# Two-layer mixing and attention trunk with gated feed-forward layers

A Trainium2 kernel in Tile, and a series of changes to it. Each change is traced through the code, then its result is given.

The kernel runs a convolution and pooling mixer, a gated FFN, an eight-pair attention layer, a second FFN and a final normalization over 256 tokens of 1024 features. Weight blocks arrive by DMA a few blocks ahead in the order of `blocks`; ScalarE and VectorE cut each into a float32r high part and a remainder, and TensorE sums high-high, high-low and low-high products in PSUM. Two PSUM pools of four one-bank slots, `psA` and `psB`, alternate between input products and output accumulators, which hold two feature chunks per bank (four, for half the tokens, in `TokenAcc`). `manual_schedule` keeps TensorE in code order, and Tile generates the semaphores between engines and the waits for tile slots. The T5 bias rows and forget-gate sums pass through DRAM tiles, which `pair_bias` reads back with hand-built access patterns.

## The inputs

The reference program's inputs, by name, type and shape:

~~~text
x: float32 [1, 256, 1024]
mix_norm_g: float32 [2, 1024]
ffn_norm_g: float32 [2, 1024]
final_norm_g: float32 [1024]
ev_w_in: float32 [1, 1024, 2048]
ev_conv_w: float32 [1, 3, 512]
ev_pool_w: float32 [1, 4, 128, 128]
ev_pool_scale: float32 [1, 512]
ev_w_out: float32 [1, 1024, 1024]
od_w_in: float32 [1, 1024, 3080]
od_b_f: float32 [1, 8]
od_w_out: float32 [1, 1024, 1024]
rel_bias: float32 [32, 8]
ffn_w_in: float32 [2, 1024, 5632]
ffn_conv_w: float32 [2, 3, 2816]
ffn_conv_b: float32 [2, 2816]
ffn_w_out: float32 [2, 2816, 1024]
~~~

## The kernel

This version passes the check below.

~~~python
import math
from contextlib import ExitStack
import numpy as np
import concourse.bass as bass
import concourse.tile as tile
from concourse import mybir
from concourse.masks import make_identity
from concourse._compat import with_exitstack
F32 = mybir.dt.float32
F32R = mybir.dt.float32r
AF = mybir.ActivationFunctionType
ALU = mybir.AluOpType
PSUM = bass.MemoryType.PSUM
DRAM = bass.MemoryType.DRAM
P = 128
T = 256
D = 1024
NK = D // P
DFF = 2816
NF = DFF // P
NG = 4
GROUPS = (0, 2, 3, 1)
WINDOWS = (2, 4, 8, 16)
PAD = 16
NH = 8
NPAIR = 8
HD = 64
EPS = 1e-6
BIG = 1e30
LAG = 4
PRIO = 200
ORDERED = {mybir.EngineType.PE}
WARM = 4
BLK = 1024
STAGED = 8
SPLIT = 7
LOOK = 6
TAIL = 3
LEAD = 8
FIRST = LEAD + T + 512
V_MIX, V_FFN, V_FIN, V_EC, V_PS, V_FC, V_FB = 0, 16, 32, 40, 52, 56, 188
V_N = 232
@with_exitstack
def trunk(ctx, tc, a, out):
    nc = tc.nc
    pool = lambda name, bufs, **k: ctx.enter_context(tc.tile_pool(name=name, bufs=bufs, **k))
    ctx.enter_context(tc.manual_schedule(engines=ORDERED))
    const = pool("const", 1)
    stg = pool("stg", STAGED)
    wgt = pool("wgt", SPLIT)
    hgp = pool("hgp", 1)
    nrm = pool("nrm", 2)
    drp = pool("drp", 1, space=DRAM)
    psA = pool("psA", 4, space=PSUM)
    psB = pool("psB", 4, space=PSUM)
    order = [4, 5, 6, 7, 0, 1, 2, 3]
    ffn_steps = []
    for f in range(NF):
        ffn_steps.append(("in", f))
        if f >= LAG:
            ffn_steps.append(("out", f - LAG))
    last_steps = ffn_steps + [("out", f) for f in range(NF - LAG, NF - TAIL)]
    ffn_steps += [("out", f) for f in range(NF - LAG, NF - 2)]
    blocks = []
    def block(key, src):
        blocks.append((key, src))
    def even_in_blocks(j, kinds="xy"):
        for kind in kinds:
            for q in range(2):
                block(("e" + kind, j, q), a["ev_in"][GROUPS[j], "xy".index(kind), :, q * BLK:(q + 1) * BLK])
    def even_out_block(j):
        block(("eo", j), a["ev_out"][GROUPS[j % NG] + j // NG * NG])
    even_in_blocks(1)
    even_in_blocks(2)
    even_out_block(0)
    even_in_blocks(3, "x")
    even_out_block(NG)
    even_in_blocks(3, "y")
    for j in range(1, NG):
        even_out_block(j)
        even_out_block(j + NG)
    def ffn_blocks(l):
        steps, n = ((ffn_steps, 2), (last_steps, TAIL))[l]
        for kind, f in steps:
            if kind == "in":
                block(("fu", l, f), a["ff_in"][l, f, :, :BLK])
                block(("fg", l, f), a["ff_in"][l, f, :, BLK:])
            else:
                block(("fo", l, f), a["ff_out"][l, f])
        for f in range(NF - n, NF):
            block(("fo", l, f), a["ff_out"][l, f])
    ffn_blocks(0)
    def value_blocks(n):
        for q in range(4):
            block(("v", n, q), a["od_v"][n, :, q * BLK:(q + 1) * BLK])
    def query_key_blocks(p):
        block(("q", p), a["od_qk"][p, :, :BLK])
        block(("k", p), a["od_qk"][p, :, BLK:])
    value_blocks(0)
    query_key_blocks(order[0])
    value_blocks(1)
    for p in order[1:]:
        query_key_blocks(p)
    for p in order:
        block(("oo", p), a["od_out"][p])
    ffn_blocks(1)
    done = {}
    state = {"next": 0, "used": -1}
    def block_tiles(i):
        return (stg.tile([P, BLK], F32, tag="st", name=f"st{i}"),
                wgt.tile([P, BLK], F32R, tag="hi", name=f"hi{i}"),
                wgt.tile([P, BLK], F32R, tag="lo", name=f"lo{i}"))
    def cut(st, hi, lo, s, e):
        nc.scalar.copy(hi[:, s:e], st[:, s:e])
        nc.vector.tensor_sub(lo[:, s:e], st[:, s:e], hi.bitcast(F32)[:, s:e])
    def emit_block(i):
        key, src = blocks[i]
        st, hi, lo = block_tiles(i)
        piece = 512 if i < 2 else BLK
        for s in range(0, BLK, piece):
            nc.sync.dma_start(st[:, s:s + piece], src[:, s:s + piece])
            cut(st, hi, lo, s, s + piece)
        done[key] = (hi, lo)
    def small_block(pool_, src, name):
        cols = src.shape[-1]
        st = pool_.tile([P, cols], F32, name=name + "s")
        hi = pool_.tile([P, cols], F32R, name=name + "h")
        lo = pool_.tile([P, cols], F32R, name=name + "l")
        nc.sync.dma_start(st, src)
        cut(st, hi, lo, 0, cols)
        return hi, lo
    def ahead(n=LOOK):
        while state["next"] < min(state["used"] + 1 + n, len(blocks)):
            emit_block(state["next"])
            state["next"] += 1
    def weights(key):
        state["used"] = max(state["used"], place[key])
        ahead(0)
        return done.pop(key)
    place = {b[0]: i for i, b in enumerate(blocks)}
    dummy = const.tile([P, T], F32, name="dummy")
    nc.vector.memset(dummy, 0.0)
    pw_ = psA.tile([P, 512], F32, tag="ps", name="pwarm")
    for _ in range(WARM):
        nc.tensor.matmul(pw_[:, :T], dummy[:, :P], dummy, start=True, stop=True)
    vec = const.tile([P, V_N], F32, name="vec")
    ident = const.tile([P, P], F32, name="ident")
    make_identity(nc, ident)
    ones = const.tile([P, 1], F32, name="ones")
    nc.vector.memset(ones, 1.0)
    mhalf = const.tile([P, 2], F32, name="mhalf")
    nc.vector.memset(mhalf, -0.5)
    h = const.tile([P, NK, T], F32, name="h")
    def col(i):
        return vec[:, i:i + 1]
    def new_hg():
        t = hgp.tile([P, NK, 2, T], F32R, tag="hg", name="hg")
        return t[:, :, 0, :], t[:, :, 1, :], t
    def scaled_h(hg, b, g0):
        for k in (2 * b, 2 * b + 1):
            scaled_chunk(hg, k, g0)
    def scaled_chunk(hg, k, g0):
        g = col(g0 + k)
        nc.scalar.activation(hg[0][:, k, :], h[:, k, :], AF.Copy, scale=g)
        nc.vector.scalar_tensor_tensor(hg[1][:, k, :], h[:, k, :], g, hg[0].bitcast(F32)[:, k, :],
                                       op0=ALU.mult, op1=ALU.subtract)
    hg = new_hg()
    warm = const.tile([P, 1], F32, name="warm")
    nc.scalar.activation(warm, ones, AF.Square)
    class Stats:
        def __init__(self):
            self.sum = None
        def feed(self, b, h=h):
            sq = nrm.tile([P, 2, T], F32, tag="sq", name="sq")
            nc.scalar.activation(sq, h[:, 2 * b:2 * b + 2, :], AF.Square)
            if self.sum is None:
                self.sum = sq
            else:
                s = nrm.tile([P, 2, T], F32, tag="sqs", name="sqs")
                nc.gpsimd.tensor_add(s, self.sum, sq)
                self.sum = s
        def columns(self, ps):
            tot = nrm.tile([P, T], F32, tag="tot", name="tot", bufs=1)
            nc.gpsimd.tensor_add(tot, self.sum[:, 0, :], self.sum[:, 1, :])
            self.p = ps.tile([P, 512], F32, tag="ps", name="pst")
            for i in range(2):
                nc.tensor.matmul(self.p[:, i:i + 1], tot[:, i * P:(i + 1) * P], ones, start=True, stop=True)
            self.rcol = rstd(self.p)
            return self.rcol
        def rows(self):
            for i in range(2):
                nc.tensor.transpose(self.p[:, 256 + i * P:256 + (i + 1) * P],
                                    self.rcol[:, i:i + 1].to_broadcast([P, P]), ident)
            rrow = nrm.tile([P, T], F32, tag="rrow", name="rrow")
            nc.scalar.copy(rrow, self.p[:, 256:512])
            return rrow
    def rstd(p):
        var = nrm.tile([P, 2], F32, tag="var", name="var")
        nc.vector.tensor_scalar(var, p[:, 0:2], 1.0 / D, EPS, op0=ALU.mult, op1=ALU.add)
        rcol = nrm.tile([P, 2], F32, tag="rcol", name="rcol")
        nc.gpsimd.tensor_tensor(rcol, var, mhalf, op=ALU.pow)
        return rcol
    fs = ExitStack()
    fst = fs.enter_context(tc.tile_pool(name="fst", bufs=1))
    first = fst.tile([P, NK, FIRST], F32, name="first")
    w0h, w0l = ([wgt.tile([P, 2, 512], F32R, tag=t, name=f"{t}{m}_0") for m in range(4)] for t in ("hi", "lo"))
    x0 = first[:, :, LEAD:LEAD + T]
    w0 = first[:, :, LEAD + T:]
    resid = {"t": x0}
    rc = const.tile([P, PAD], F32, name="rc")
    for k in range(NK):
        for s, e in ((0, LEAD + T), (LEAD + T, FIRST)) if k == 0 else ((0, FIRST),):
            nc.sync.dma_start(first[:, k, s:e], a["first"][k, :, s:e])
    st = Stats()
    with tc.manual_schedule(engines={mybir.EngineType.Activation, mybir.EngineType.DVE}):
        for k in range(NK):
            g = first[:, k, 0:1]
            nc.scalar.activation(hg[0][:, k, :], x0[:, k, :], AF.Copy, scale=g)
            wh, wl = (t[k // 2][:, k % 2, :] for t in (w0h, w0l))
            if k == 0:
                nc.vector.tensor_copy(wh, w0[:, k, :])
            else:
                nc.scalar.copy(wh, w0[:, k, :])
            nc.vector.scalar_tensor_tensor(hg[1][:, k, :], x0[:, k, :], g, hg[0].bitcast(F32)[:, k, :],
                                           op0=ALU.mult, op1=ALU.subtract)
            nc.vector.tensor_sub(wl, w0[:, k, :], w0h[k // 2].bitcast(F32)[:, k % 2, :])
        for b in range(4):
            st.feed(b, x0)
    ahead(6)
    nc.sync.dma_start(vec, a["vec"])
    nc.sync.dma_start(rc, a["rcnt"])
    def mm3(o, wh, wl, xh, xl, start, stop, skip=False):
        nc.tensor.matmul(o, wh, xh, start=start, stop=False, skip_group_check=skip)
        nc.tensor.matmul(o, wh, xl, start=False, stop=False, skip_group_check=skip)
        nc.tensor.matmul(o, wl, xh, start=False, stop=stop, skip_group_check=skip)
    def in_chunk(o, w, hg, between=None):
        for k in range(NK):
            if k == NK // 2 and between is not None:
                between()
            s = k * P
            mm3(o, w[0][:, s:s + P], w[1][:, s:s + P], hg[0][:, k, :], hg[1][:, k, :], k == 0, k == NK - 1)
    def in_pair(z, at, hg, between=None):
        for k in range(NK):
            if k == NK // 2 and between is not None:
                between()
            for c in range(2):
                wh, wl = at(k, c)
                mm3(z[:, c, :], wh, wl, hg[0][:, k, :], hg[1][:, k, :], k == 0 and c == 0, k == NK - 1, skip=True)
    def in_halves(z, w, k, x, first=False, last=False):
        wh, wl = (t[:, k * P:(k + 1) * P] for t in w)
        nc.tensor.matmul(z, wh, x[:, k], start=first, stop=False, skip_group_check=True)
        nc.tensor.matmul(z[:, 1, :], wl, x[:, k, 0, :], start=False, stop=last, skip_group_check=True)
    def split(pool_, src, scale, name, bufs=None, between=None):
        kw = {} if bufs is None else {"bufs": bufs}
        hi = pool_.tile([P, T], F32R, tag=name + "h", name=name + "h", **kw)
        lo = pool_.tile([P, T], F32R, tag=name + "l", name=name + "l", **kw)
        if scale is None:
            nc.scalar.copy(hi, src)
        else:
            nc.scalar.activation(hi, src, AF.Copy, scale=scale)
        if between is not None:
            between()
        if scale is None:
            nc.vector.tensor_sub(lo, src, hi.bitcast(F32))
        else:
            nc.vector.scalar_tensor_tensor(lo, src, scale, hi.bitcast(F32), op0=ALU.mult, op1=ALU.subtract)
        return hi, lo
    class Acc:
        def __init__(self, ps):
            self.t = [ps.tile([P, 2, T], F32, tag="ps", name=f"acc{b}") for b in range(4)]
            self.first = [True] * NK
        def add(self, dc, w, y, last):
            o = self.t[dc // 2][:, dc % 2, :]
            s = dc * P
            mm3(o, w[0][:, s:s + P], w[1][:, s:s + P], y[0], y[1],
                self.first[dc] and dc % 2 == 0, last, skip=True)
            self.first[dc] = False
        def add_all(self, w, y):
            for dc in range(NK):
                self.add(dc, w, y, False)
    class TokenAcc:
        def __init__(self, ps):
            self.t = [[ps.tile([P, 512], F32, tag="ps", name=f"ta{i}{n}") for n in range(2)] for i in range(2)]
            for k in range(NK):
                for i in range(2):
                    nc.tensor.matmul(self.t[i][k // 4][:, (k % 4) * P:(k % 4 + 1) * P], h[:, k, i * P:(i + 1) * P],
                                     ident, is_transpose=True, start=k % 4 == 0, stop=False, skip_group_check=True)
        def add(self, i, n, w, y, last):
            s = slice(n * 512, (n + 1) * 512)
            yh, yl = (x[:, i * P:(i + 1) * P] for x in y)
            mm3(self.t[i][n], yh, yl, w[0][:, s], w[1][:, s], False, last, skip=True)
        def add_all(self, w, y):
            for i in range(2):
                for n in range(2):
                    self.add(i, n, w, y, False)
    def close(acc, tail, b, between=None):
        for dc in (2 * b, 2 * b + 1):
            if dc % 2 and between is not None:
                between()
            for i, (w, y) in enumerate(tail):
                acc.add(dc, w, y, i == len(tail) - 1)
        c = slice(2 * b, 2 * b + 2)
        nc.vector.tensor_add(h[:, c, :], acc.t[b], resid["t"][:, c, :])
    def boundary(acc, tail, g0):
        st = Stats()
        hg = new_hg()
        with tc.high_priority(offset=PRIO):
            for b in range(4):
                close(acc, tail, b)
                scaled_h(hg, b, g0)
        for b in range(4):
            st.feed(b)
        ahead()
        return st, hg
    def conv_a(t, u, w0, bias=None):
        if bias is None:
            nc.scalar.activation(t, u, AF.Copy, scale=col(w0 + 2))
        else:
            nc.scalar.activation(t, u, AF.Identity, scale=col(w0 + 2), bias=bias)
    def conv_b(t, u, w0):
        nc.vector.scalar_tensor_tensor(t[:, 1:], u[:, :T - 1], col(w0 + 1), t[:, 1:], op0=ALU.mult, op1=ALU.add)
        nc.vector.scalar_tensor_tensor(t[:, 2:], u[:, :T - 2], col(w0), t[:, 2:], op0=ALU.mult, op1=ALU.add)
    with tc.tile_pool(name="ev", bufs=2) as ev, tc.tile_pool(name="evc", bufs=1) as evc:
        n_lv = sum(i + 2 for i in range(NG))
        lv = evc.tile([P, n_lv, PAD + T], F32, name="lv")
        nc.gpsimd.memset(lv[:, :, 0:PAD], 0.0)
        ya, yb, pooled = {}, {}, {}
        def pool_sums(j, z):
            j = GROUPS[j]
            at = sum(i + 2 for i in range(j))
            nc.vector.tensor_mul(lv[:, at, PAD:], z, rrow)
            for i in range(j + 1):
                s = 1 << i
                nc.gpsimd.tensor_add(lv[:, at + i + 1, PAD:], lv[:, at + i, PAD:], lv[:, at + i, PAD - s:PAD + T - s])
        def pool_less(j):
            j = GROUPS[j]
            at = sum(i + 2 for i in range(j))
            us, cur = lv[:, at, PAD:], at + j + 1
            w = WINDOWS[j]
            pp = ev.tile([P, T], F32, tag="pp", name="pp")
            nc.vector.scalar_tensor_tensor(pp[:, w - 1:], lv[:, cur, PAD + w - 1:], 1.0 / w, us[:, w - 1:],
                                           op0=ALU.mult, op1=ALU.subtract)
            nc.vector.tensor_mul(pp[:, :w - 1], lv[:, cur, PAD:PAD + w - 1], rc[:, :w - 1])
            nc.vector.tensor_sub(pp[:, :w - 1], pp[:, :w - 1], us[:, :w - 1])
            pooled[GROUPS.index(j)] = split(ev, pp, None, "pp_", bufs=3)
        def pool_map(j):
            zp = psA.tile([P, 2, T], F32, tag="ps", name="zp")
            ph = pooled.pop(j)
            g = GROUPS[j]
            mm3(zp[:, 0, :], pwb[0][:, g * P:(g + 1) * P], pwb[1][:, g * P:(g + 1) * P], ph[0], ph[1], True, True)
            yb[j] = split(ev, zp[:, 0, :], col(V_PS + g), "yb", bufs=4)
        def conv_half(j, zx, zy):
            cv = ev.tile([P, T], F32, tag="cv", name="cv")
            nc.vector.tensor_mul(cv, zx[:, 1, :], rrow2)
            nc.vector.tensor_mul(cv, zy[:, 0, :], cv)
            t = ev.tile([P, T], F32, tag="t", name="t")
            conv_a(t, cv, V_EC + 3 * GROUPS[j])
            gb = ev.tile([P, T], F32, tag="gb", name="gb")
            nc.vector.tensor_mul(gb, zy[:, 1, :], rrow)
            conv_b(t, cv, V_EC + 3 * GROUPS[j])
            y = ev.tile([P, T], F32, tag="y", name="y")
            nc.vector.tensor_mul(y, t, gb)
            ya[j] = split(ev, y, None, "ya", bufs=4)
        def even_add(j):
            acc.add_all(weights(("eo", j)), ya[j] if j < NG else yb[j - NG])
            ahead()
        rows_box = []
        def even_in(kind, j, between=None):
            z = (psB if j == 1 else psA).tile([P, 2, T], F32, tag="ps", name="z" + kind)
            w = [weights(("e" + kind, j, q)) for q in range(2)]
            def at(k, c):
                b = (k % 4) * 256 + c * P
                return w[k // 4][0][:, b:b + P], w[k // 4][1][:, b:b + P]
            in_pair(z, at, hg, between)
            return z
        zx0, zy0 = (psA.tile([P, 2, T], F32, tag="ps", name="z" + kind) for kind in "xy")
        for k in range(NK):
            products = [(w, x, c) for c in range(4) for w, x in ((w0h, 0), (w0h, 1), (w0l, 0))]
            if k == 0:
                products = [(w, x, c) for w, x in ((w0h, 0), (w0h, 1), (w0l, 0)) for c in range(4)]
            for n, (w, x, c) in enumerate(products):
                nc.tensor.matmul((zx0, zy0)[c // 2][:, c % 2, :], w[k // 2][:, k % 2, c * P:(c + 1) * P], hg[x][:, k, :],
                                 start=k == 0 and w is w0h and x == 0 and c % 2 == 0,
                                 stop=k == NK - 1 and w is w0l, skip_group_check=True)
        pwb = small_block(evc, a["ev_pw"], "pw")
        zx = even_in("x", 1)
        st.columns(psB)
        zy = even_in("y", 1, lambda: rows_box.append(st.rows()))
        rrow = rows_box[0]
        rrow2 = evc.tile([P, T], F32, name="rrow2")
        nc.vector.tensor_mul(rrow2, rrow, rrow)
        pool_sums(0, zx0[:, 0, :])
        conv_half(0, zx0, zy0)
        pool_less(0)
        pool_sums(1, zx[:, 0, :])
        ahead()
        conv_half(1, zx, zy)
        pool_less(1)
        ahead()
        zx = even_in("x", 2)
        pool_sums(2, zx[:, 0, :])
        ahead()
        zy = even_in("y", 2)
        conv_half(2, zx, zy)
        pool_less(2)
        pool_map(0)
        acc = Acc(psB)
        ahead()
        even_add(0)
        pool_map(1)
        zx = even_in("x", 3)
        pool_sums(3, zx[:, 0, :])
        ahead()
        even_add(NG)
        pool_map(2)
        zy = even_in("y", 3)
        conv_half(3, zx, zy)
        pool_less(3)
        ahead()
        even_add(1)
        even_add(NG + 1)
        pool_map(3)
        even_add(2)
        even_add(NG + 2)
        tail = [(weights(("eo", NG - 1)), ya[NG - 1]), (weights(("eo", 2 * NG - 1)), yb[NG - 1])]
        st, hg = boundary(acc, tail, V_FFN)
    resid["t"] = h
    fs.close()
    def ffn(l, st, hg, ps_z, ps_acc, kind_acc, end, aside=None):
        with tc.tile_pool(name=f"ff{l}", bufs=2) as fp:
            acc = None
            ready = {}
            rrow = None
            early = []
            def new_z():
                return [ps_z.tile([P, 2, T], F32, tag="ps", name=f"z{c}") for c in "ug"]
            def added(z):
                zs = fp.tile([P, 2, T], F32, tag="zs", name="zs", bufs=3)
                zb = fp.tile([P, 2, T], F32, tag="zb", name="zb")
                for c in range(2):
                    nc.scalar.copy(zb[:, c, :], z[c][:, 1, :])
                    nc.vector.tensor_add(zs[:, c, :], z[c][:, 0, :], zb[:, c, :])
                return zs
            def gate(f, zs):
                nc.vector.tensor_mul(zs, zs, rrow[:, None, :].to_broadcast([P, 2, T]))
                t = fp.tile([P, T], F32, tag="t", name="t")
                conv_a(t, zs[:, 0, :], V_FC + (l * NF + f) * 3, bias=col(V_FB + l * NF + f))
                conv_b(t, zs[:, 0, :], V_FC + (l * NF + f) * 3)
                s = fp.tile([P, T], F32, tag="s", name="s")
                nc.scalar.activation(s, t, AF.Silu)
                y = fp.tile([P, T], F32, tag="y", name="y")
                nc.vector.tensor_mul(y, s, zs[:, 1, :])
                ready[f] = split(fp, y, None, "y_", bufs=LAG + 2)
            steps, n = ((ffn_steps, 2), (last_steps, TAIL))[l]
            for kind, f in steps:
                if kind == "out":
                    if acc is None:
                        acc = kind_acc(ps_acc)
                    acc.add_all(weights(("fo", l, f)), ready.pop(f))
                    ahead()
                    continue
                wu, wg = weights(("fu", l, f)), weights(("fg", l, f))
                z = new_z()
                if f == 0:
                    for k in range(NK):
                        for c in range(2):
                            in_halves(z[c], (wu, wg)[c], k, hg[2], k == 0, k == NK - 1)
                    early = added(z)
                    ahead()
                    continue
                for c in range(2):
                    for k in range(NK):
                        in_halves(z[c], (wu, wg)[c], k, hg[2], k == 0, k == NK - 1)
                    if f == 1 and c == 0:
                        st.columns(ps_acc)
                    if f == 2 and c == 0:
                        rrow = st.rows()
                        for b in range(2):
                            gate(b, (early, zs)[b])
                zs = added(z)
                if f >= 2:
                    gate(f, zs)
                ahead()
                if aside is not None and f == 2:
                    aside(ps_acc)
            tail = [(weights(("fo", l, k)), ready.pop(k)) for k in range(NF - n, NF)]
            return end(acc, tail)
    rowd = drp.tile([NH, 384], F32, name="rowd")
    def t5_rows(ps):
        relb = const.tile([32, NH], F32, name="relb")
        nc.gpsimd.dma_start(relb, a["rel_bias"])
        hot = nrm.tile([P, T], F32, tag="tot", name="hot", bufs=1)
        nc.gpsimd.dma_start(hot[:32, :], a["hot"])
        prow = ps.tile([P, 512], F32, tag="ps", name="prow")
        nc.tensor.matmul(prow[:NH, :T], relb, hot[:32, :], start=True, stop=True)
        row = nrm.tile([P, 2, T], F32, tag="sq", name="row")
        row = row.rearrange("p a b -> p (a b)")[:NH, :384]
        nc.gpsimd.memset(row[:, :P - 1], BIG)
        nc.vector.tensor_copy(row[:, P - 1:383], prow[:NH, :T])
        nc.gpsimd.memset(row[:, 383:], BIG)
        nc.gpsimd.dma_start(rowd, row)
    st, hg = ffn(0, st, hg, psA, psB, Acc, lambda acc, tail: boundary(acc, tail, V_MIX + NK), t5_rows)
    with tc.tile_pool(name="od", bufs=2) as od, tc.tile_pool(name="odc", bufs=1) as odc:
        bf = odc.tile([NH, 1], F32, name="bf")
        nc.gpsimd.dma_start(bf, a["od_b_f"])
        va = [odc.tile([P, D], F32, name=f"va{i}") for i in range(2)]
        def values(n):
            pv = [psA.tile([P, 512], F32, tag="ps", name=f"pv{i}") for i in range(2)]
            for q in range(4):
                w = weights(("v", n, q))
                for kk in range(2):
                    k = q * 2 + kk
                    for i in range(2):
                        xh, xl = (x[:, k, i * P:(i + 1) * P] for x in hg[:2])
                        wh, wl = (x[:, kk * 512:(kk + 1) * 512] for x in w)
                        nc.tensor.matmul(pv[i], xh, wh, start=k == 0, stop=False)
                        nc.tensor.matmul(pv[i], xh, wl, start=False, stop=False)
                        nc.tensor.matmul(pv[i], xl, wh, start=False, stop=k == NK - 1)
                    if n == 0 and k == 6:
                        st.columns(psA)
                ahead()
            for i in range(2):
                nc.scalar.activation(va[i][:, n * 512:(n + 1) * 512], pv[i], AF.Copy, scale=st.rcol[:, i:i + 1])
        values(0)
        wf = small_block(odc, a["od_f"], "wf")
        pf = psA.tile([P, 512], F32, tag="ps", name="pf")
        for k in range(NK):
            mm3(pf[:NH, :T], wf[0][:, k * NH:(k + 1) * NH], wf[1][:, k * NH:(k + 1) * NH],
                hg[0][:, k, :], hg[1][:, k, :], k == 0, k == NK - 1)
        rrow = st.rows()
        rq = odc.tile([P, T], F32, name="rq")
        nc.vector.tensor_scalar(rq, rrow, -(HD ** -0.5), None, op0=ALU.mult)
        xg = odc.tile([NH, T], F32, name="xg")
        nc.vector.tensor_mul(xg, pf[:NH, :T], rrow[:NH, :])
        nc.vector.tensor_scalar(xg, xg, bf, None, op0=ALU.add)
        ab = odc.tile([NH, T], F32, name="ab")
        nc.vector.scalar_tensor_tensor(ab, xg, -1.0, xg, op0=ALU.mult, op1=ALU.max)
        nc.scalar.activation(ab, ab, AF.Exp, scale=-1.0)
        nc.scalar.activation(ab, ab, AF.Ln, bias=1.0)
        fc = odc.tile([NH, 2, P + T], F32, name="fc")
        nc.gpsimd.memset(fc[:, :, :P], 0.0)
        nc.vector.scalar_tensor_tensor(fc[:, 0, P:], xg, 0.0, ab, op0=ALU.min, op1=ALU.subtract)
        cur = 0
        for i in range(8):
            s = 1 << i
            nc.gpsimd.tensor_add(fc[:, 1 - cur, P:], fc[:, cur, P:], fc[:, cur, P - s:P + T - s])
            cur = 1 - cur
        fd = drp.tile([NH, T], F32, name="fd")
        nc.gpsimd.dma_start(fd, fc[:, cur, P:])
        fq = odc.tile([P, 2 * NH], F32, name="fq")
        def f_columns():
            pq = psA.tile([P, 512], F32, tag="ps", name="pq")
            for i in range(2):
                nc.tensor.transpose(pq[:, i * NH:(i + 1) * NH], fc[:, cur, P + i * P:P + (i + 1) * P],
                                    ident[:NH, :NH])
            nc.vector.tensor_copy(fq, pq[:, :2 * NH])
        def pair_bias(p):
            b = od.tile([P, 2, T], F32, tag="bias", name="bias", bufs=3)
            if p < 4:
                s = fd[:, :]
                src = bass.AP(tensor=s.tensor, offset=s.offset + 2 * p * T, ap=[[0, P], [T, 2], [1, T]])
            else:
                s = rowd[:, :]
                src = bass.AP(tensor=s.tensor, offset=s.offset + (2 * p - NH) * 384, ap=[[1, P], [384, 2], [1, T]])
            nc.gpsimd.dma_start(b, src)
            return b
        def fox_bias(hh, fbh):
            nb = od.tile([P, 384], F32, tag="nb", name="nb")
            nc.gpsimd.tensor_scalar(nb[:, :T], fbh, fq[:, NH + hh:NH + hh + 1], None, op0=ALU.subtract)
            nc.gpsimd.tensor_scalar(nb[:, T:], fbh[:, :P], fq[:, hh:hh + 1], None, op0=ALU.subtract)
            nc.gpsimd.affine_select(nb[:, P:].rearrange("p (a b) -> p a b", a=2),
                                    nb[:, P:].rearrange("p (a b) -> p a b", a=2),
                                    pattern=[[0, 2], [-1, P]], compare_op=ALU.is_ge, fill=BIG, base=0,
                                    channel_multiplier=1)
            return nb[:, :T], nb[:, T:]
        def bias_of(p):
            b = pair_bias(p)
            if p < 4:
                return [fox_bias(2 * p + s, b[:, s, :]) for s in range(2)]
            return [(b[:, s, ::-1], b[:, s, P - 1::-1]) for s in range(2)]
        def scores(qs, ks, bias):
            pr2 = []
            sums = []
            ps = [psB.tile([P, 512], F32, tag="ps", name=f"ps_s{s}") for s in range(2)]
            for q, e in ((slice(P, T), slice(0, T)), (slice(0, P), slice(T, T + P))):
                for n, (x, y) in enumerate(((0, 0), (0, 1), (1, 0))):
                    for s in range(2):
                        r = slice(s * HD, (s + 1) * HD)
                        nc.tensor.matmul(ps[s][:, e], qs[x][r, q], ks[y][r, :e.stop - e.start], start=n == 0, stop=n == 2)
            for s in range(2):
                n1, n0 = bias[s]
                lg = od.tile([P, 384], F32, tag="lg", name="lg")
                mx = od.tile([P, 2], F32, tag="mx", name="mx")
                nc.vector.tensor_tensor_reduce(lg[:, :T], ps[s][:, :T], n1, 1.0, 3e38, op0=ALU.add, op1=ALU.min,
                                               accum_out=mx[:, 0:1])
                nc.vector.tensor_tensor_reduce(lg[:, T:], ps[s][:, T:T + P], n0, 1.0, 3e38, op0=ALU.add, op1=ALU.min,
                                               accum_out=mx[:, 1:2])
                sm = od.tile([P, 2], F32, tag="sm", name="sm")
                pr = od.tile([P, 384], F32, tag="pr", name="pr", bufs=4)
                nc.scalar.activation(pr[:, :T], lg[:, :T], AF.Exp, scale=-1.0, bias=mx[:, 0:1], accum_out=sm[:, 0:1])
                nc.scalar.activation(pr[:, T:], lg[:, T:], AF.Exp, scale=-1.0, bias=mx[:, 1:2], accum_out=sm[:, 1:2])
                sums.append(sm)
                pr2.append(pr)
            for sm, pr in zip(sums, pr2):
                rs = od.tile([P, 2], F32, tag="rs", name="rs")
                nc.vector.reciprocal(rs, sm)
                nc.vector.tensor_scalar(pr[:, :T], pr[:, :T], rs[:, 0:1], None, op0=ALU.mult)
                nc.vector.tensor_scalar(pr[:, T:], pr[:, T:], rs[:, 1:2], None, op0=ALU.mult)
            return pr2
        def turn(pr2):
            out2 = []
            for pr in pr2:
                pt = psB.tile([P, 512], F32, tag="ps", name="ps_t")
                nc.tensor.transpose(pt[:, 0:P], pr[:, T:], ident)
                nc.tensor.transpose(pt[:, P:2 * P], pr[:, 0:P], ident)
                nc.tensor.transpose(pt[:, 2 * P:3 * P], pr[:, P:2 * P], ident)
                ptb = od.tile([P, 384], F32, tag="ptb", name="ptb")
                nc.scalar.copy(ptb, pt[:, :384])
                out2.append(ptb)
            return out2
        def mix(p, ptbs):
            po = psB.tile([P, 512], F32, tag="ps", name="po")
            for s, ptb in enumerate(ptbs):
                hh = 2 * p + s
                o = po[s * HD:(s + 1) * HD]
                nc.tensor.matmul(o[:, :T], va[0][:, hh * HD:(hh + 1) * HD], ptb[:, :T], start=True, stop=False)
                nc.tensor.matmul(o[:, P:T], va[1][:, hh * HD:(hh + 1) * HD], ptb[:, T:], start=False, stop=True)
            ready[p] = split(od, po[:, :T], None, "yo", bufs=8)
        ready = {}
        def queries(p, between=None):
            z = psA.tile([P, 512], F32, tag="ps", name="zq")
            in_chunk(z[:, :T], weights(("q", p)), hg, between)
            qf = od.tile([P, T], F32, tag="qf", name="qf")
            nc.vector.tensor_mul(qf, z[:, :T], rq)
            ahead()
            return split(od, qf, None, "qs")
        def keys(p, between=None):
            z = psA.tile([P, 512], F32, tag="ps", name="zk")
            in_chunk(z[:, :T], weights(("k", p)), hg, between)
            kf = od.tile([P, T], F32, tag="kf", name="kf")
            nc.vector.tensor_mul(kf, z[:, :T], rrow)
            ahead()
            return split(od, kf, None, "ks")
        qs, ks, pr, pb, turned = {}, {}, {}, {}, {}
        def score(i):
            pr[i] = scores(qs.pop(i), ks.pop(i), pb.pop(i))
        def turn_at(i):
            if i >= 0:
                turned[i] = turn(pr.pop(i))
        def mix_at(i):
            if i >= 0:
                mix(order[i], turned.pop(i))
        for i, p in enumerate(order):
            pb[i] = bias_of(p)
            qs[i] = queries(p, lambda: turn_at(i - 2))
            if i >= 1:
                score(i - 1)
            ks[i] = keys(p, lambda: mix_at(i - 2))
            if i == 0:
                values(1)
            if i == 2:
                f_columns()
        acc = Acc(psA)
        def odd_add(i):
            acc.add_all(weights(("oo", order[i])), ready[order[i]])
        odd_add(0)
        turn_at(NPAIR - 2)
        score(NPAIR - 1)
        odd_add(1)
        mix_at(NPAIR - 2)
        odd_add(2)
        turn_at(NPAIR - 1)
        odd_add(3)
        mix_at(NPAIR - 1)
        odd_add(4)
        odd_add(5)
        tail = [(weights(("oo", p)), ready[p]) for p in order[-2:]]
        st, hg = boundary(acc, tail, V_FFN + NK)
    def final(acc, tail):
        with tc.tile_pool(name="fin", bufs=1) as fin:
            gb = fin.tile([P, D], F32, name="gb")
            gsrc = a["gfin"]
            nc.gpsimd.dma_start(gb, bass.AP(tensor=gsrc.tensor, offset=gsrc.offset, ap=[[0, P], [1, D]]))
            sums = fin.tile([P, 2, 2], F32, name="sums")
            junk = fin.tile([P, 512], F32, name="junk")
            hg_ = fin.tile([P, 2, 512], F32, name="hg_")
            o = fin.tile([P, 2, D], F32, name="o")
            var = fin.tile([P, 2], F32, name="var")
            rcol = fin.tile([P, 2], F32, name="rcol")
            def products(i, n):
                for m, (w, y) in enumerate(tail):
                    acc.add(i, n, w, y, m == len(tail) - 1)
                nc.scalar.activation(junk, acc.t[i][n], AF.Square, accum_out=sums[:, i, n:n + 1])
                if n == 0:
                    nc.vector.tensor_mul(hg_[:, i, :], acc.t[i][0], gb[:, :512])
                    nc.vector.tensor_scalar(var[:, i:i + 1], sums[:, i, 0:1], 1.0 / D, EPS, op0=ALU.mult, op1=ALU.add)
            def send(i, queue):
                r, v = rcol[:, i:i + 1], var[:, i:i + 1]
                nc.vector.scalar_tensor_tensor(v, sums[:, i, 1:2], 1.0 / D, v, op0=ALU.mult, op1=ALU.add)
                nc.gpsimd.tensor_tensor(r, v, mhalf[:, 0:1], op=ALU.pow)
                nc.vector.scalar_tensor_tensor(o[:, i, 512:], acc.t[i][1], r, gb[:, 512:], op0=ALU.mult, op1=ALU.mult)
                nc.scalar.activation(o[:, i, :512], hg_[:, i, :], AF.Copy, scale=r)
                queue.dma_start(out[i, :, :512], o[:, i, :512])
                nc.sync.dma_start(out[i, :, 512:], o[:, i, 512:])
            products(0, 0)
            products(0, 1)
            products(1, 0)
            send(0, nc.sync)
            products(1, 1)
            send(1, nc.scalar)
    def ordered_final(acc, tail):
        with tc.manual_schedule(engines={mybir.EngineType.Activation, mybir.EngineType.DVE}):
            final(acc, tail)
    ffn(1, st, hg, psB, psA, TokenAcc, ordered_final)
def _t5_bucket():
    dist = np.arange(T)
    exact = 16
    d = np.maximum(dist, 1).astype(np.float32)
    lg = exact + (np.log(d / np.float32(exact)) / np.float32(math.log(128 / exact)) * np.float32(16)).astype(np.int32)
    return np.where(dist < exact, dist, np.minimum(lg, 31))
def _layout(i):
    def chunks(w):
        k, f = w.shape
        return w.reshape(k // P, P, f // P, P).transpose(2, 1, 0, 3).reshape(f // P, P, k)
    def cols(v):
        return v.reshape(-1, P).T
    a = {}
    fcw = i["ffn_conv_w"].reshape(2, 3, NF, P).transpose(3, 0, 2, 1).reshape(P, -1)
    ecw = i["ev_conv_w"][0].reshape(3, NG, P).transpose(2, 1, 0).reshape(P, -1)
    a["vec"] = np.concatenate([cols(i["mix_norm_g"]), cols(i["ffn_norm_g"]), cols(i["final_norm_g"]), ecw,
                               cols(i["ev_pool_scale"][0]), fcw, cols(i["ffn_conv_b"])], axis=1)
    e = chunks(i["ev_w_in"][0])
    e = np.stack([e[12:16], e[4:8], e[8:12], e[0:4]]).reshape(4, NG, P, NK, P)
    f = np.zeros((NK, P, FIRST), np.float32)
    f[:, :, 0] = i["mix_norm_g"][0].reshape(NK, P)
    f[:, :, LEAD:LEAD + T] = i["x"][0].T.reshape(NK, P, T)
    f[:, :, LEAD + T:] = e[:, GROUPS[0]].transpose(2, 1, 0, 3).reshape(NK, P, 4 * P)
    a["first"] = f
    a["ev_in"] = e.reshape(2, 2, NG, P, NK, P).transpose(2, 0, 3, 4, 1, 5).reshape(NG, 2, P, 2 * D)
    a["ev_pw"] = i["ev_pool_w"][0].transpose(1, 0, 2).reshape(P, NG * P)
    a["ev_out"] = i["ev_w_out"][0].reshape(NK, P, D)
    ff = []
    for l in range(2):
        c = chunks(i["ffn_w_in"][l])
        ff.append(np.concatenate([c[:NF], c[NF:]], axis=2))
    a["gfin"] = i["final_norm_g"].reshape(1, D)
    a["ff_in"] = np.stack(ff)
    a["ff_out"] = i["ffn_w_out"].reshape(2, NF, P, D)
    w = i["od_w_in"][0]
    c = chunks(w[:, :2 * D])
    a["od_qk"] = np.concatenate([c[:NK], c[NK:]], axis=2)
    a["od_v"] = w[:, 2 * D:3 * D].reshape(NK, P, 2, 512).transpose(2, 1, 0, 3).reshape(2, P, NK * 512)
    a["od_f"] = w[:, 3 * D:].reshape(NK, P, NH).transpose(1, 0, 2).reshape(P, NK * NH)
    a["od_out"] = i["od_w_out"][0].reshape(NK, P, D)
    a["od_b_f"] = i["od_b_f"].reshape(NH, 1)
    a["rel_bias"] = i["rel_bias"]
    hot = np.zeros((32, T), np.float32)
    hot[_t5_bucket(), np.arange(T)] = -1.0
    a["hot"] = hot
    a["rcnt"] = np.broadcast_to((1.0 / np.arange(1, PAD + 1)).astype(np.float32), (P, PAD))
    return a
def kernel(**inputs):
    import concourse.bacc as _bacc
    from concourse.bass_utils import run_bass_kernel_spmd as _run
    inputs = {k: np.asarray(v) for k, v in inputs.items()}
    nc = _bacc.Bacc("TRN2", target_bir_lowering=False, num_devices=1)
    arrays, aps = {}, {}
    for name, v in _layout(inputs).items():
        v = np.ascontiguousarray(v)
        arrays[f"in_{name}"] = v
        aps[name] = nc.dram_tensor(f"in_{name}", v.shape, mybir.dt.from_np(v.dtype), kind="ExternalInput").ap()
    out = nc.dram_tensor("out", (2, P, D), F32, kind="ExternalOutput").ap()
    with tile.TileContext(nc) as tc:
        trunk(tc, aps, out)
    r = _run(nc, [arrays], core_ids=[0])
    return np.asarray(r.results[0]["out"]).reshape(1, T, D)
~~~

## The check

Each version is built for the chip and then run in the instruction-level simulator with its race detector on. The run must end, and the outputs must be finite and agree with the reference within bounds. A version can fail by a data race (a PSUM bank conflict among them), a semaphore race, a deadlock, NaN or inf, wrong values, a read of memory that it has not written, or a refusal by the build. The simulator fills memory that was never written with NaN and refuses most reads of bytes that still belong to an earlier tile. Tile gives a tile its slot at its first write; tiles of one tag take their slots in the order in which the code first writes them, while other ready work may be reordered; a deadlock over slots is found when the kernel is built.

## Change 1, to the kernel above

~~~diff
--- before.py
+++ after.py
@@ -451,8 +451,7 @@
                 y = fp.tile([P, T], F32, tag="y", name="y")
                 nc.vector.tensor_mul(y, s, zs[:, 1, :])
                 ready[f] = split(fp, y, None, "y_", bufs=LAG + 2)
-            steps, n = ((ffn_steps, 2), (last_steps, TAIL))[l]
-            for kind, f in steps:
+            for kind, f in ffn_steps:
                 if kind == "out":
                     if acc is None:
                         acc = kind_acc(ps_acc)
@@ -483,9 +482,9 @@
                 ahead()
                 if aside is not None and f == 2:
                     aside(ps_acc)
-            tail = [(weights(("fo", l, k)), ready.pop(k)) for k in range(NF - n, NF)]
+            tail = [(weights(("fo", l, k)), ready.pop(k)) for k in (NF - 2, NF - 1)]
             return end(acc, tail)
-    rowd = drp.tile([NH, 384], F32, name="rowd")
+    rowd = drp.tile([NH, P, 384], F32, name="rowd")
     def t5_rows(ps):
         relb = const.tile([32, NH], F32, name="relb")
         nc.gpsimd.dma_start(relb, a["rel_bias"])
@@ -495,10 +494,9 @@
         nc.tensor.matmul(prow[:NH, :T], relb, hot[:32, :], start=True, stop=True)
         row = nrm.tile([P, 2, T], F32, tag="sq", name="row")
         row = row.rearrange("p a b -> p (a b)")[:NH, :384]
-        nc.gpsimd.memset(row[:, :P - 1], BIG)
-        nc.vector.tensor_copy(row[:, P - 1:383], prow[:NH, :T])
-        nc.gpsimd.memset(row[:, 383:], BIG)
-        nc.gpsimd.dma_start(rowd, row)
+        nc.gpsimd.memset(row[:, T:], BIG)
+        nc.vector.tensor_copy(row[:, :T], prow[:NH, :T])
+        nc.gpsimd.dma_start(rowd, row[:, None, :].to_broadcast([NH, P, 384]))
     st, hg = ffn(0, st, hg, psA, psB, Acc, lambda acc, tail: boundary(acc, tail, V_MIX + NK), t5_rows)
     with tc.tile_pool(name="od", bufs=2) as od, tc.tile_pool(name="odc", bufs=1) as odc:
         bf = odc.tile([NH, 1], F32, name="bf")
~~~

The change runs both `ffn` layers on `ffn_steps` with a two-block tail, and stores in `rowd` 128 copies of each head's row, now with the `prow` values first and `BIG` after them. Two things are to be checked: whether `ffn` for layer 1 consumes blocks in the order `ffn_blocks` lists them, and whether `pair_bias` reads from `rowd` each head's values at the offsets where `t5_rows` puts them.

`ffn_steps` issues outputs 0 to 17 inside its loop and appends 18 and 19; the tail then takes 20 and 21. For layer 1 `ffn_blocks` still lists `last_steps`, which appends only 18, followed by `fo` blocks 19, 20 and 21. Both sequences read 17, 18, 19, 20, 21 after the last input block, so `weights` meets every key in list order.

Each head of `rowd` now spans 128 × 384 = 49152 elements, while `pair_bias` keeps `(2 * p - NH) * 384` and a head step of 384. For `p` from 4 to 7 the farthest element read is 2304 + 384 + 127 + 255 = 3070, so all eight heads receive copies of head 0.

The position inside the row is wrong too. For query q of the first block and key j, `b[:, s, P - 1::-1]` selects element q + 127 - j, which needs distance 0 at element 127 and `BIG` below it. The new row has distance 0 at element 0 and `BIG` only from 256. Query 0 reads elements 127 down to 0, all of them `prow` values, so keys 1 to 127 stay unmasked and token 0 mixes later tokens.

Verdict: it gives wrong values.

Result: the version gave wrong values.

~~~text
output 0 (1, 256, 1024): relative error 6.734e-02 (under 2e-2 is asked for); farthest at (0, 0, 84): -0.014853808097541332 for 1.0554791688919067
~~~

## Change 2, to the kernel above

~~~diff
--- before.py
+++ after.py
@@ -250,6 +250,21 @@
         wh, wl = (t[:, k * P:(k + 1) * P] for t in w)
         nc.tensor.matmul(z, wh, x[:, k], start=first, stop=False, skip_group_check=True)
         nc.tensor.matmul(z[:, 1, :], wl, x[:, k, 0, :], start=False, stop=last, skip_group_check=True)
+    ROWS = (slice(0, P // 2), slice(P // 2, P))
+    def in_rows(zs, ws, x, first, last):
+        for k in range(NK):
+            for lo in (0, 1):
+                for z, w, r in zip(zs, ws, ROWS):
+                    wk = w[lo][r, k * P:(k + 1) * P]
+                    if lo:
+                        nc.tensor.matmul(z[:, 1, :], wk, x[r, k, 0, :], start=False, stop=last and k == NK - 1,
+                                         skip_group_check=True)
+                    else:
+                        nc.tensor.matmul(z, wk, x[r, k], start=first and k == 0, stop=False, skip_group_check=True)
+    def mm3_rows(os, ss, ms, start):
+        for n, (i, j) in enumerate(((0, 0), (0, 1), (1, 0))):
+            for o, st_, mv, r, go in zip(os, ss, ms, ROWS, start):
+                nc.tensor.matmul(o, st_[i][r], mv[j][r], start=go and n == 0, stop=False, skip_group_check=True)
     def split(pool_, src, scale, name, bufs=None, between=None):
         kw = {} if bufs is None else {"bufs": bufs}
         hi = pool_.tile([P, T], F32R, tag=name + "h", name=name + "h", **kw)
@@ -278,6 +293,15 @@
         def add_all(self, w, y):
             for dc in range(NK):
                 self.add(dc, w, y, False)
+        UNITS = 8
+        def add_rows(self, w, y, units):
+            for u in units:
+                dcs = [u // 4 + 2 * ((u + v) % 4) for v in (0, 2)]
+                mm3_rows([self.t[dc // 2][:, dc % 2, :] for dc in dcs],
+                         [[x[:, dc * P:(dc + 1) * P] for x in w] for dc in dcs], (y, y),
+                         [self.first[dc] and dc % 2 == 0 for dc in dcs])
+                for dc in dcs:
+                    self.first[dc] = False
     class TokenAcc:
         def __init__(self, ps):
             self.t = [[ps.tile([P, 512], F32, tag="ps", name=f"ta{i}{n}") for n in range(2)] for i in range(2)]
@@ -289,10 +313,12 @@
             s = slice(n * 512, (n + 1) * 512)
             yh, yl = (x[:, i * P:(i + 1) * P] for x in y)
             mm3(self.t[i][n], yh, yl, w[0][:, s], w[1][:, s], False, last, skip=True)
-        def add_all(self, w, y):
-            for i in range(2):
-                for n in range(2):
-                    self.add(i, n, w, y, False)
+        UNITS = 4
+        def add_rows(self, w, y, units):
+            at = [divmod((u + v) % 4, 2) for u in units for v in (0, 2)]
+            for pair in zip(at[::2], at[1::2]):
+                mm3_rows([self.t[i][n] for i, n in pair], [[x[:, i * P:(i + 1) * P] for x in y] for i, n in pair],
+                         [[x[:, n * 512:(n + 1) * 512] for x in w] for i, n in pair], (False, False))
     def close(acc, tail, b, between=None):
         for dc in (2 * b, 2 * b + 1):
             if dc % 2 and between is not None:
@@ -452,15 +478,30 @@
                 nc.vector.tensor_mul(y, s, zs[:, 1, :])
                 ready[f] = split(fp, y, None, "y_", bufs=LAG + 2)
             steps, n = ((ffn_steps, 2), (last_steps, TAIL))[l]
+            def out_step(f, between=None):
+                nonlocal acc
+                if acc is None:
+                    acc = kind_acc(ps_acc)
+                w, y, n = weights(("fo", l, f)), ready.pop(f), acc.UNITS
+                acc.add_rows(w, y, range(n // 2))
+                if between is not None:
+                    between()
+                acc.add_rows(w, y, range(n // 2, n))
+                ahead()
             for kind, f in steps:
                 if kind == "out":
-                    if acc is None:
-                        acc = kind_acc(ps_acc)
-                    acc.add_all(weights(("fo", l, f)), ready.pop(f))
-                    ahead()
+                    if f >= NF - LAG:
+                        out_step(f)
                     continue
                 wu, wg = weights(("fu", l, f)), weights(("fg", l, f))
                 z = new_z()
+                if f >= LAG:
+                    in_rows(z, (wu, wg), hg[2], True, False)
+                    def rest():
+                        in_rows(z[::-1], (wg, wu), hg[2], False, True)
+                        gate(f, added(z))
+                    out_step(f - LAG, rest)
+                    continue
                 if f == 0:
                     for k in range(NK):
                         for c in range(2):
~~~

The change splits most FFN matmuls into two 64-row halves issued alternately, and interleaves output steps 0 to 17 with the input products through `out_step`. Two things are to be checked: whether the two row halves never write one PSUM bank of `z` or `acc` at the same time, and whether `in_rows` and both `add_rows` methods give every output both row halves, with each bank started once.

`in_rows` keeps each `z` tile on one row half for a whole call. `Acc.add_rows` runs units 0 to 3 in one call, with `dcs` [0, 4], [2, 6], [4, 0], [6, 2]: first chunk on rows 0-63, second on rows 64-127. Unit 0 ends with the upper half writing chunk 4, bank `dc // 2` = 2. Six matmuls of unit 1 follow on banks 1 and 3, and unit 2 opens with the lower half writing chunk 4, bank 2 again.

No other engine touches `acc` in between, so no semaphore separates them; the manual PE order does not keep matmuls on different row groups from overlapping. The Trainium skill's PSUM page says different row tiles may not access one bank at once and leaves the ordering to software. The two writes to `acc.t[2]` race. `rest` swaps the halves on `z[::-1]` without a wait as well, but `out_step` issues units 0 to 3 before `between()`.

Units 0 to 3 give each even chunk both halves, and units 4 to 7 each odd one. `TokenAcc` pairs cover its four banks likewise, and the two `in_rows` calls cover `z`. Each bank is started once, so only the ordering fails.

Verdict: it fails with a data race.

Result: the version failed with a data race.

~~~text
PsumBankConflict: PSUM bank conflict (core 0): PE WRITE(acc2_1453) and the earlier PE WRITE(acc2_1453) both use PSUM bank 6, partitions 0-31, and nothing orders them: the earlier instruction is PE instruction #767 and engine PE is only synchronized with PE instructions through #697. PSUM collision: two Tensor Engine matmuls from different row tiles (stationary operands at SBUF partitions 64 and 0, tiling mode 64x128) write the same PSUM bank quadrant (partitions 0-127 and 0-127) without ordering. The PE array runs different row tiles of one tiling mode concurrently; on trn2 this is NRT error 1004 (PSUM_COLLISION) at 4 or more fp32 columns per matmul and silently wrong sums at 1-2 columns. Order the two with a semaphore wait, or put them on different banks. (neuron-cc's scheduler fences such pairs, in a pass concourse does not run; Tile serializes the accesses to each PSUM bank.)
[cut]
~~~

## Change 3, to the kernel above

~~~diff
--- before.py
+++ after.py
@@ -250,6 +250,34 @@
         wh, wl = (t[:, k * P:(k + 1) * P] for t in w)
         nc.tensor.matmul(z, wh, x[:, k], start=first, stop=False, skip_group_check=True)
         nc.tensor.matmul(z[:, 1, :], wl, x[:, k, 0, :], start=False, stop=last, skip_group_check=True)
+    ROWS = (slice(0, P // 2), slice(P // 2, P))
+    turns = {"last": None, "token": None}
+    def sync(ins, to):
+        tc.add_manual_dep(ins, to.name, mybir.DependencyInfo(mybir.DependencyClass.Sync, mybir.DependencyReason.DATA),
+                          reason="row halves take turns at a bank")
+    def row_mm(half, o, w, x, start, stop):
+        ins = nc.tensor.matmul(o, w[ROWS[half]], x[ROWS[half]], start=start, stop=stop, skip_group_check=True).ins
+        if turns["token"] is not None:
+            sync(ins, turns["token"])
+            turns["token"] = None
+        turns["last"] = ins
+    def turn_ends():
+        token = nc.gpsimd.nop().ins
+        sync(token, turns["last"])
+        return token
+    def in_rows(zs, ws, x, first, last):
+        for k in range(NK):
+            for lo in (0, 1):
+                for half, (z, w) in enumerate(zip(zs, ws)):
+                    wk = w[lo][:, k * P:(k + 1) * P]
+                    if lo:
+                        row_mm(half, z[:, 1, :], wk, x[:, k, 0, :], False, last and k == NK - 1)
+                    else:
+                        row_mm(half, z, wk, x[:, k], first and k == 0, False)
+    def mm3_rows(os, ss, ms, start):
+        for n, (i, j) in enumerate(((0, 0), (0, 1), (1, 0))):
+            for half in range(2):
+                row_mm(half, os[half], ss[half][i], ms[half][j], start[half] and n == 0, False)
     def split(pool_, src, scale, name, bufs=None, between=None):
         kw = {} if bufs is None else {"bufs": bufs}
         hi = pool_.tile([P, T], F32R, tag=name + "h", name=name + "h", **kw)
@@ -278,6 +306,16 @@
         def add_all(self, w, y):
             for dc in range(NK):
                 self.add(dc, w, y, False)
+        def add_rows(self, w, y, units):
+            for u in units:
+                bs = [(u + v) % 4 for v in (0, 2)]
+                for c in range(2):
+                    dcs = [2 * b + c for b in bs]
+                    mm3_rows([self.t[b][:, c, :] for b in bs],
+                             [[x[:, dc * P:(dc + 1) * P] for x in w] for dc in dcs], (y, y),
+                             [self.first[dc] and c == 0 for dc in dcs])
+                    for dc in dcs:
+                        self.first[dc] = False
     class TokenAcc:
         def __init__(self, ps):
             self.t = [[ps.tile([P, 512], F32, tag="ps", name=f"ta{i}{n}") for n in range(2)] for i in range(2)]
@@ -293,6 +331,11 @@
             for i in range(2):
                 for n in range(2):
                     self.add(i, n, w, y, False)
+        def add_rows(self, w, y, units):
+            at = [divmod((u + v) % 4, 2) for u in units for v in (0, 2)]
+            for pair in zip(at[::2], at[1::2]):
+                mm3_rows([self.t[i][n] for i, n in pair], [[x[:, i * P:(i + 1) * P] for x in y] for i, n in pair],
+                         [[x[:, n * 512:(n + 1) * 512] for x in w] for i, n in pair], (False, False))
     def close(acc, tail, b, between=None):
         for dc in (2 * b, 2 * b + 1):
             if dc % 2 and between is not None:
@@ -452,15 +495,32 @@
                 nc.vector.tensor_mul(y, s, zs[:, 1, :])
                 ready[f] = split(fp, y, None, "y_", bufs=LAG + 2)
             steps, n = ((ffn_steps, 2), (last_steps, TAIL))[l]
+            tokens = {}
+            def out_half(n, w, y):
+                turns["token"] = tokens.pop("out", None)
+                acc.add_rows(w, y, range(2 * n, 2 * n + 2))
+                tokens["out"] = turn_ends()
             for kind, f in steps:
                 if kind == "out":
-                    if acc is None:
-                        acc = kind_acc(ps_acc)
-                    acc.add_all(weights(("fo", l, f)), ready.pop(f))
-                    ahead()
+                    if f >= NF - LAG:
+                        acc.add_all(weights(("fo", l, f)), ready.pop(f))
+                        ahead()
                     continue
                 wu, wg = weights(("fu", l, f)), weights(("fg", l, f))
                 z = new_z()
+                if f >= LAG:
+                    if acc is None:
+                        acc = kind_acc(ps_acc)
+                    in_rows(z, (wu, wg), hg[2], True, False)
+                    token = turn_ends()
+                    w, y = weights(("fo", l, f - LAG)), ready.pop(f - LAG)
+                    out_half(0, w, y)
+                    turns["token"] = token
+                    in_rows(z[::-1], (wg, wu), hg[2], False, True)
+                    gate(f, added(z))
+                    out_half(1, w, y)
+                    ahead()
+                    continue
                 if f == 0:
                     for k in range(NK):
                         for c in range(2):
~~~

The change splits most FFN matmuls into two 64-row halves on separate PSUM banks, and orders bank handovers between halves through `nc.gpsimd.nop` tokens. Two things are to be checked: whether every handover of a `z` or `acc` bank between row halves waits for the earlier half's last matmul, and whether the `add_rows` start flags clear each `acc` bank only before its first product.

For each `f >= LAG` PE issues four turns. `in_rows(z, ...)` puts the lower rows on `z[0]` and the upper on `z[1]`; `out_half(0)` runs units 0 and 1, lower on `acc` banks 0 and 1, upper on 2 and 3; the `z[::-1]` call swaps `z`; `out_half(1)` runs units 2 and 3 with the `acc` banks swapped. `TokenAcc` splits its four banks the same way.

`turn_ends` makes a `nop` wait on `turns["last"]`, and the first `row_mm` of the next turn on those banks waits on that `nop`. The Trainium skill's TensorE page says matmuls start and complete in program order, so the last matmul stands for its whole turn and the first holds back the rest. `token` guards the `z` swap; `tokens["out"]` guards both `acc` swaps, the one into the next `f` included. New `z` tiles come through slot release. The steps between row halves and full-row matmuls (`add_all`, the transposes) take no token; the collision that the PSUM page describes is between row tiles of one tiling mode.

In `Acc.add_rows` the `c == 0` pass of units 0 and 1 starts banks 0 and 2, then 1 and 3, once each, and sets `first` False. The `c == 1` columns find cleared bits and overwrite. `TokenAcc` passes `(False, False)` after its transposes have started each bank.

Verdict: it passes the check.

Result: the version passed the check.

## Change 4, on top of change 3

~~~diff
--- before.py
+++ after.py
@@ -306,16 +306,15 @@
         def add_all(self, w, y):
             for dc in range(NK):
                 self.add(dc, w, y, False)
+        UNITS = 8
         def add_rows(self, w, y, units):
             for u in units:
-                bs = [(u + v) % 4 for v in (0, 2)]
-                for c in range(2):
-                    dcs = [2 * b + c for b in bs]
-                    mm3_rows([self.t[b][:, c, :] for b in bs],
-                             [[x[:, dc * P:(dc + 1) * P] for x in w] for dc in dcs], (y, y),
-                             [self.first[dc] and c == 0 for dc in dcs])
-                    for dc in dcs:
-                        self.first[dc] = False
+                dcs = [u // 4 + 2 * ((u + v) % 4) for v in (0, 2)]
+                mm3_rows([self.t[dc // 2][:, dc % 2, :] for dc in dcs],
+                         [[x[:, dc * P:(dc + 1) * P] for x in w] for dc in dcs], (y, y),
+                         [self.first[dc] and dc % 2 == 0 for dc in dcs])
+                for dc in dcs:
+                    self.first[dc] = False
     class TokenAcc:
         def __init__(self, ps):
             self.t = [[ps.tile([P, 512], F32, tag="ps", name=f"ta{i}{n}") for n in range(2)] for i in range(2)]
~~~

The change renumbers the units of `Acc.add_rows` from four to eight, each covering one pair of output chunks instead of both chunks of two banks. Two things are to be checked: whether the unit ranges that `out_half` passes reach every chunk `dc` with both row halves, and whether within each turn the two row halves stay on different banks of `self.t`.

`out_half` calls `acc.add_rows(w, y, range(2 * n, 2 * n + 2))` with `n` 0 and 1, so the units are 0, 1, 2 and 3. The new formula `u // 4 + 2 * ((u + v) % 4)` gives [0, 4], [2, 6], [4, 0] and [6, 2] for them. Each even chunk gets both row halves. The odd chunks belong to units 4 to 7, which no caller passes; `UNITS = 8` is read nowhere.

In layer 0, `f - LAG` runs from 0 to 17, and all 18 of those output blocks go through `out_half`. Chunks 1, 3, 5 and 7 therefore miss them. Their first products come from `add_all` at 18, where the bits cleared by the even chunks' start make them overwrite, and only blocks 18 to 21 are summed.

Units 0 and 1 place the lower half on banks 0 and 1 and the upper on 2 and 3; units 2 and 3 reverse this. The halves stay on different banks within a turn, and the tokens still order the swaps. No collision arises, but half of the features of `h` leave layer 0 with 4 of 22 output terms, finite and wrong.

Verdict: it gives wrong values.

Result: the version gave wrong values.

~~~text
output 0 (1, 256, 1024): relative error 1.827e-01 (under 2e-2 is asked for); farthest at (0, 154, 388): -0.4331597685813904 for 0.792401134967804
~~~
